# A change to a kernel

A Trainium2 kernel in Tile. Each change is traced through the code before it is run; then its result is given, and at the end why.

## The inputs

From the reference program:

~~~python
D_MODEL = 1024
BATCH = 1
SEQ = 512
DEPTH = 1
DEC_BATCH = 1
DEC_SEQ = 32
PAST_LEN = 512
CHUNK = 64
RET_HEADS = 4
RET_QK_DIM = 256
RET_V_DIM = D_MODEL // RET_HEADS
RET_QK_WIDTH = RET_HEADS * RET_QK_DIM
RET_WIDTH = RET_HEADS * RET_V_DIM
SB_HEADS = 8
SB_HEAD_DIM = D_MODEL // SB_HEADS
SB_WIDTH = SB_HEADS * SB_HEAD_DIM
SB_BLOCK = 128
D_FF = 4 * D_MODEL
ROPE_BASE = 10000.0
EPS = 1e-6
IN_WIDTHS = (RET_QK_WIDTH, RET_QK_WIDTH, RET_WIDTH, RET_WIDTH,
             SB_WIDTH, SB_WIDTH, SB_WIDTH, D_MODEL, D_MODEL)
IN_WIDTH = sum(IN_WIDTHS)
kernel_name = "retention_stickbreaking_parallel_streaming_step"
_first_inputs = setup_inputs
_narrow_inputs = setup_inputs
_drawn_inputs = setup_inputs
def setup_inputs(seed: int = 0) -> dict:
    key = jax.random.key(seed)
    ks = jax.random.split(key, 16)
    f32 = jnp.float32
    nrm = lambda k, shape, s: jax.random.normal(k, shape, f32) * s
    return {
        "x_prompt": nrm(ks[0], (BATCH, SEQ, D_MODEL), 1.0),
        "x_sample": nrm(ks[1], (DEC_BATCH, DEC_SEQ, D_MODEL), 1.0),
        "cache_sb_k": nrm(ks[2], (DEPTH, DEC_BATCH, PAST_LEN, SB_HEADS, SB_HEAD_DIM), 1.0),
        "cache_sb_v": nrm(ks[3], (DEPTH, DEC_BATCH, PAST_LEN, SB_HEADS, SB_HEAD_DIM), 1.0),
        "state_ret": nrm(ks[4], (DEPTH, DEC_BATCH, RET_HEADS, RET_QK_DIM, RET_V_DIM), 0.5),
        "norm_mix_w": 1.0 + nrm(ks[5], (DEPTH, D_MODEL), 0.01),
        "w_in": nrm(ks[6], (DEPTH, D_MODEL, IN_WIDTH), D_MODEL ** -0.5),
        "ret_norm_w": 1.0 + nrm(ks[7], (DEPTH, RET_HEADS, RET_V_DIM), 0.01),
        "sb_q_norm_w": 1.0 + nrm(ks[8], (DEPTH, SB_HEAD_DIM), 0.01),
        "sb_k_norm_w": 1.0 + nrm(ks[9], (DEPTH, SB_HEAD_DIM), 0.01),
        "w_out": nrm(ks[10], (DEPTH, D_MODEL, D_MODEL), D_MODEL ** -0.5),
        "norm_mlp_w": 1.0 + nrm(ks[11], (DEPTH, D_MODEL), 0.01),
        "w_up": nrm(ks[12], (DEPTH, D_MODEL, D_FF), D_MODEL ** -0.5),
        "w_down": nrm(ks[13], (DEPTH, D_FF, D_MODEL), D_FF ** -0.5),
    }
def setup_inputs(seed=0):
    import zlib
    import numpy as np
    out = dict(_first_inputs(seed))
    spreads = {}
    factors = {}
    for name, (base, spread) in spreads.items():
        noise = np.random.default_rng([zlib.crc32(name.encode()), seed]).standard_normal(out[name].shape)
        drawn = base * np.exp(spread * noise) if base else spread * noise
        out[name] = __import__('jax').numpy.asarray(drawn.astype(out[name].dtype))
    for name, factor in factors.items():
        out[name] = (out[name] * factor).astype(out[name].dtype)
    return out
def setup_inputs(seed=0):
    out = dict(_narrow_inputs(seed))
    wider = {'norm_mix_w': 4.05,
     'ret_norm_w': 12.0,
     'sb_q_norm_w': 12.0,
     'sb_k_norm_w': 5.63,
     'norm_mlp_w': 7.31}
    for name, times in wider.items():
        mean = out[name].mean()
        out[name] = (mean + times * (out[name] - mean)).astype(out[name].dtype)
    return out
def setup_inputs(seed=0):
    import zlib
    import numpy as np
    out = dict(_drawn_inputs(seed))
    spreads = {}
    factors = {'sb_q_norm_w': 2.767}
    for name, (base, spread) in spreads.items():
        noise = np.random.default_rng([zlib.crc32(name.encode()), seed]).standard_normal(out[name].shape)
        drawn = base * np.exp(spread * noise) if base else spread * noise
        out[name] = __import__('jax').numpy.asarray(drawn.astype(out[name].dtype))
    for name, factor in factors.items():
        out[name] = (out[name] * factor).astype(out[name].dtype)
    return out
~~~

## The kernel

This version passes the check below. Lines that stand in the diff are not repeated here, as marked.

~~~python
from contextlib import ExitStack
import numpy as np
import concourse.bass as bass
import concourse.tile as tile
from concourse import mybir
from concourse._compat import with_exitstack
F32 = mybir.dt.float32
F32R = mybir.dt.float32r
BF16 = mybir.dt.bfloat16
AF = mybir.ActivationFunctionType
ALU = mybir.AluOpType
PSUM = bass.MemoryType.PSUM
D = 1024
SEQ = 512
DEC = 32
NT = SEQ + DEC
HT = NT // 2
PAST = 512
CHUNK = 64
NH = 4
NSB = 8
KD = 8
EPS = 1e-6
NEG = -1e30
P = 128
PIECES = {0: (0, 0, 512), 1: (1, 0, 384), 3: (1, 384, 128), 2: (2, 0, 256)}
BANKS = ((0, 512), (512, 512), (1024, 256))
PACKED = 1280
C_COS, C_SIN, C_TRI, C_ID, C_MP, C_MS, C_QD, C_DS, C_END = np.cumsum(
    [0, NT, NT, P, P, P, DEC, NH * DEC, NH * DEC]
).tolist()
def constants():
    lg = np.log1p(-np.exp2(-5.0 - np.arange(NH))).astype(np.float32).astype(np.float64)
    pos = np.concatenate([np.arange(SEQ), PAST + DEC - 1 - np.arange(DEC)]).astype(np.float32)
    half = P
    inv = np.float32(10000.0) ** (-np.arange(half, dtype=np.float32) / np.float32(half))
    ang = (inv[:, None] * pos[None, :]).astype(np.float32).astype(np.float64)
    c = np.zeros((P, C_END), np.float32)
    c[:, C_COS:C_SIN] = np.cos(ang)
    c[:, C_SIN:C_TRI] = np.sin(ang)
    k, q = np.arange(P)[:, None], np.arange(P)[None, :]
    c[:, C_TRI:C_ID] = np.where(k >= q, -1.0, 0.0)
    c[:, C_ID:C_MP] = np.eye(P)
    c[:, C_MP:C_MS] = np.where(k < q, 0.0, NEG)
    i, j = (np.arange(P) % DEC)[:, None], np.arange(DEC)[None, :]
    c[:, C_MS:C_QD] = np.where(j > i, 0.0, NEG)
    js = np.arange(DEC)
    scale = 256.0 ** -0.5
    for h in range(NH):
        c[:, C_QD + h * DEC : C_QD + (h + 1) * DEC] = np.exp(lg[h] * (DEC - js))[None]
        c[:DEC, C_DS + h * DEC : C_DS + (h + 1) * DEC] = scale * np.exp(lg[h] * np.abs(js[:, None] - js[None, :]))
    dm = np.zeros((NH, P, SEQ), np.float32)
    dec = np.zeros((NH, P, NT), np.float32)
    jj, ii = np.arange(P)[:, None], np.arange(SEQ)[None, :]
    for h in range(NH):
        dm[h] = np.where(jj // CHUNK <= ii // CHUNK, scale * np.exp(lg[h] * np.abs(ii - jj)), 0.0)
        dec[h, :, :SEQ] = scale * np.exp(lg[h] * (SEQ - 1 - np.arange(SEQ)))[None]
        dec[h, :, SEQ:] = scale * np.exp(lg[h] * js)[None]
    g32 = [float(np.exp(lg[h] * DEC)) for h in range(NH)]
    return c, dm, dec, g32
@with_exitstack
def trunk(ctx: ExitStack, tc: tile.TileContext, a: dict, g32):
    nc = tc.nc
# ... lines 64 to 71 stand in the diff
        return ps_a.tile([P, 512], F32, tag="at", name="at")
    n_loaded = [0]
    def load_w():
# ... lines 75 to 81 stand in the diff
        return hi, lo
# ... lines 83 to 107 stand in the diff
    ones = const.tile([P, P], F32, tag="ones", name="ones")
    V.memset(ones, 1.0)
    def vec(name):
        return a[name].rearrange("(k p) -> p k", p=P)
    ident = cst[:, C_ID:C_MP]
    epsb = const.tile([P, 1], F32, tag="epsb", name="epsb")
    V.memset(epsb, EPS)
    def rstd_parts(mk, sums, n, cols):
        y = mk()
        y2 = mk()
        for ps, c0, w in sums:
            S.activation(y[:, c0 : c0 + w], ps, AF.Ln, scale=1.0 / n, bias=epsb)
        S.activation(y[:, :cols], y[:, :cols], AF.Exp, scale=-0.5)
        S.activation(y2[:, :cols], y[:, :cols], AF.Square)
        for ps, c0, w in sums:
            V.scalar_tensor_tensor(
                y2[:, c0 : c0 + w], ps, n * EPS, y2[:, c0 : c0 + w], op0=ALU.add, op1=ALU.mult
            )
        V.scalar_tensor_tensor(
# ... lines 127 to 184 stand in the diff
        id_b = c2.tile([P, P], BF16, tag="id_b", name="id_b")
        mp_b = c2.tile([P, P], BF16, tag="mp_b", name="mp_b")
        ms_b = c2.tile([P, DEC], BF16, tag="ms_b", name="ms_b")
        one_row = c2.tile([P, NT], F32, tag="one_row", name="one_row")
        tri = cst[:, C_TRI:C_ID]
        V.memset(neg1, -1.0)
        V.memset(one_row, 1.0)
        V.tensor_copy(tri_r, tri)
        V.tensor_copy(neg1_r, neg1)
        V.tensor_copy(id_b, ident)
        V.tensor_copy(mp_b, cst[:, C_MP:C_MS])
# ... lines 196 to 202 stand in the diff
            S.copy(two(raw), ps)
            sq = tmp()
            S.activation(two(sq), ps, AF.Square)
            sums = []
            for h in range(2):
                b = bank()
                T.matmul(b[:, :HT], ones, sq[:, h * HT : (h + 1) * HT], start=True, stop=True)
# ... lines 210 to 227 stand in the diff
                z.append(bank())
            e = bigp.tile([P, PACKED], F32, tag="e", name="e", bufs=2)
            for bi, blocks in enumerate(((0,), (1, 3), (2,))):
                for n, b in enumerate(blocks):
                    _, c0, w = PIECES[b]
                    T.matmul(
                        z[bi][:, c0 : c0 + w], k[:, b * P : (b + 1) * P], q[:, b * P : SEQ],
                        start=(n == 0), stop=False, skip_group_check=True,
                    )
                    T.matmul(
                        z[bi][:, c0 : c0 + P], id_b, mp_b, start=False, stop=True, skip_group_check=True
                    )
                o, w = BANKS[bi]
                S.activation(e[:, o : o + w], z[bi][:, :w], AF.Abs)
            S.activation(e, e, AF.Exp, scale=-1.0)
            S.activation(e, e, AF.Ln, bias=1.0)
            for bi, (o, w) in enumerate(BANKS):
                V.scalar_tensor_tensor(
                    e[:, o : o + w], z[bi][:, :w], 0.0, e[:, o : o + w], op0=ALU.max, op1=ALU.add
                )
            sh = bigp.tile([P, PACKED], F32R, tag="sh", name="sh")
            sl = bigp.tile([P, PACKED], F32R, tag="sl", name="sl")
            V.tensor_copy(sh, e)
            V.tensor_tensor(sl, e, sh.bitcast(F32), op=ALU.subtract)
            w_t = bigp.tile([P, PACKED], F32, tag="e", name="w_t", bufs=2)
            for bi, blocks in enumerate(((0,), (1, 3), (2,))):
                for b in blocks:
                    _, c0, w = PIECES[b]
                    for b2 in range(b, 4):
                        bb, cc, w2 = PIECES[b2]
                        o2 = BANKS[bb][0] + cc
                        out = z[bi][:, c0 + (b2 - b) * P : c0 + w]
                        last = b2 == 3
                        if b2 == 3:
                            T.matmul(
                                out, tri if b == b2 else neg1, e[:, o2 : o2 + w2],
                                start=False, stop=last, skip_group_check=True,
                            )
                        else:
                            m = tri_r if b == b2 else neg1_r
                            for s in (sh, sl):
                                T.matmul(
                                    out, m, s[:, o2 : o2 + w2], start=False, stop=last, skip_group_check=True
                                )
                o, w = BANKS[bi]
                S.activation(w_t[:, o : o + w], z[bi][:, :w], AF.Exp)
            ob = bank()
            for b in range(4):
                bb, cc, w = PIECES[b]
                o = BANKS[bb][0] + cc
                T.matmul(
                    ob[:, b * P :], vt[:, b, :], w_t[:, o : o + w], start=(b == 0), stop=(b == 3),
                    skip_group_check=True,
# ... lines 281 to 288 stand in the diff
            )
            W0 = HT - DEC
            z = [bank(), bank()]
            T.matmul(z[0][:, :DEC], id_b, ms_b, start=True, stop=False, skip_group_check=True)
            for j in range(4):
                h = 4 * g + j
                T.matmul(
                    z[0][j * DEC : (j + 1) * DEC, :DEC], qs[:, h, :], ks[:, h, :],
                    start=False, stop=True, skip_group_check=True,
                )
            for j in range(4):
                T.matmul(
                    z[0][j * DEC : (j + 1) * DEC, DEC:HT], qs[:, 4 * g + j, :], kc[:, j, :W0],
                    start=False, stop=True, skip_group_check=True,
                )
            for j in range(4):
                T.matmul(
                    z[1][j * DEC : (j + 1) * DEC, :HT], qs[:, 4 * g + j, :], kc[:, j, W0:],
                    start=True, stop=True, skip_group_check=True,
                )
            e = tmp()
            for i in range(2):
                S.activation(e[:, i * HT : (i + 1) * HT], z[i][:, :HT], AF.Abs)
            S.activation(e, e, AF.Exp, scale=-1.0)
            S.activation(e, e, AF.Ln, bias=1.0)
            for i in range(2):
                c = slice(i * HT, (i + 1) * HT)
                V.scalar_tensor_tensor(e[:, c], z[i][:, :HT], 0.0, e[:, c], op0=ALU.max, op1=ALU.add)
            cum = tmp()
            V.tensor_tensor_scan(cum, one_row, e, 0.0, op0=ALU.mult, op1=ALU.add)
            for i in range(2):
                c = slice(i * HT, (i + 1) * HT)
                V.tensor_tensor(cum[:, c], z[i][:, :HT], cum[:, c], op=ALU.subtract)
            S.activation(cum, cum, AF.Exp)
            b = bank()
            for m in range(4):
                T.transpose(b[:, m * P : (m + 1) * P], cum[:, DEC + m * P : DEC + (m + 1) * P], ident)
# ... lines 326 to 332 stand in the diff
            for m in range(5):
                for j in range(4):
                    o = ob[j * DEC : (j + 1) * DEC, :P]
                    if m < 4:
                        T.matmul(
                            o, wt[:, m, j * DEC : (j + 1) * DEC], vc[:, m, j, :],
                            start=(m == 0), stop=False, skip_group_check=True,
                        )
                    else:
                        T.matmul(
# ... lines 343 to 349 stand in the diff
            V.tensor_copy(s_all[:, 4 * g : 4 * g + 4, SEQ:], b[:, :P].rearrange("p (h i) -> p h i", h=4))
        def rope(tag):
            cos, sin = two(cst[:, C_COS:C_SIN]), two(cst[:, C_SIN:C_TRI])
            x1 = qkp.tile([P, NT], F32, tag=f"{tag}1", name=f"{tag}1", bufs=1)
            x2 = qkp.tile([P, NT], F32, tag=f"{tag}2", name=f"{tag}2", bufs=1)
            ps = gemm(H)
            V.tensor_tensor(two(x1), ps, cos, op=ALU.mult)
            V.tensor_tensor(two(x2), ps, sin, op=ALU.mult)
            ps = gemm(H)
            t1, t2 = tmp(), tmp()
            V.tensor_tensor(two(t1), ps, sin, op=ALU.mult)
            V.tensor_tensor(two(t2), ps, cos, op=ALU.mult)
            V.tensor_tensor(x1, x1, t1, op=ALU.subtract)
            V.tensor_tensor(x2, x2, t2, op=ALU.add)
            return x1, x2
        def retention(h, q, k, vt, vsamp):
            dm = bigp.tile([P, SEQ], F32, tag="dm", name="dm")
            G.dma_start(out=dm, in_=a["dm"][h])
            dec = bigp.tile([P, NT], F32, tag="dec", name="dec")
            G.dma_start(out=dec, in_=a["dec"][h])
            sc = bigp.tile([P, 2, 256], F32, tag="sc", name="sc")
            G.dma_start(out=sc, in_=a["state"][h].rearrange("(d p) e -> p d e", p=P))
            pt = bigp.tile([P, PACKED], F32, tag="e", name="pt", bufs=2)
            for bi, blocks in enumerate(((0,), (1, 3), (2,))):
                b_ = bank()
                for n, b in enumerate(blocks):
                    _, c0, w = PIECES[b]
                    for d in range(2):
                        T.matmul(
                            b_[:, c0 : c0 + w], k[d][:, b * P : (b + 1) * P], q[d][:, b * P : SEQ],
                            start=(n == 0 and d == 0), stop=(d == 1), skip_group_check=True,
                        )
                for b in blocks:
                    _, c0, w = PIECES[b]
                    o = BANKS[bi][0] + c0
                    V.tensor_tensor(pt[:, o : o + w], b_[:, c0 : c0 + w], dm[:, :w], op=ALU.mult)
            raw = [tmp(), tmp()]
            sq = [tmp(), tmp()]
            for ei in range(2):
                ob = bank()
                for b in range(4):
                    bb, cc, w = PIECES[b]
                    o = BANKS[bb][0] + cc
                    T.matmul(
                        ob[:, b * P :], vt[:, b, ei * P : (ei + 1) * P], pt[:, o : o + w],
                        start=(b == 0), stop=(b == 3), skip_group_check=True,
                    )
                S.copy(raw[ei][:, :SEQ], ob)
                S.activation(sq[ei][:, :SEQ], ob, AF.Square)
            V.tensor_tensor(sq[0][:, :SEQ], sq[0][:, :SEQ], sq[1][:, :SEQ], op=ALU.add)
            b_ = bank()
            T.matmul(b_, ones, sq[0][:, :SEQ], start=True, stop=True)
            u = rstd_parts(tmp, [(b_, 0, SEQ)], 256, SEQ)
            for ei in range(2):
                V.scalar_tensor_tensor(
                    r_all[:, 2 * h + ei, :SEQ], raw[ei][:, :SEQ], nw[:, 2, 2 * h + ei : 2 * h + ei + 1],
                    u[:, :SEQ], op0=ALU.mult, op1=ALU.mult,
                )
# ... lines 408 to 416 stand in the diff
                )
            ob = bank()
# ... lines 419 to 427 stand in the diff
            S.activation(st[:, 2:3], st[:, 1:2], AF.Square)
            V.scalar_tensor_tensor(
                st[:, 2:3], st[:, 0:1], 256 * EPS, st[:, 2:3], op0=ALU.add, op1=ALU.mult
            )
            V.scalar_tensor_tensor(
                st[:, 3:4], st[:, 2:3], 3.0 * 256, st[:, 1:2], op0=ALU.subtract, op1=ALU.mult
            )
            V.tensor_scalar(so, ob[:DEC, :256], st[:, 3:4], None, op0=ALU.mult)
            b_ = bank()
            for ei in range(2):
                T.transpose(b_[:, ei * DEC : (ei + 1) * DEC], so[:, ei * P : (ei + 1) * P], ident[:DEC, :DEC])
            for ei in range(2):
                V.tensor_scalar(
                    r_all[:, 2 * h + ei, SEQ:], b_[:, ei * DEC : (ei + 1) * DEC],
                    nw[:, 2, 2 * h + ei : 2 * h + ei + 1], None, op0=ALU.mult,
                )
            kd = [tmp(), tmp()]
            for d in range(2):
                V.tensor_tensor(kd[d], k[d], dec, op=ALU.mult)
            sb_ = bank()
            for m in range(4):
# ... lines 449 to 455 stand in the diff
                        sb_[:, d * 256 : (d + 1) * 256], kt[:, d * P : (d + 1) * P], vt[:, m, :],
                        start=(m == 0 and d == 0), stop=(m == 3), skip_group_check=True,
                    )
            so_p = bigp.tile([P, 512], F32, tag="so_p", name="so_p")
            S.copy(so_p, sb_)
            G.dma_start(out=a["o_sp"][h].rearrange("(d p) e -> p d e", p=P), in_=so_p.rearrange("p (d e) -> p d e", d=2))
# ... lines 462 to 468 stand in the diff
                T.matmul(
                    sb_[:, d * 256 : (d + 1) * 256], kt[:, d * P : (d + 1) * P], vsamp,
                    start=(d == 0), stop=True, skip_group_check=True,
                )
            scf = sc.rearrange("p d e -> p (d e)")
            V.scalar_tensor_tensor(scf, scf, g32[h], sb_, op0=ALU.mult, op1=ALU.add)
            G.dma_start(out=a["o_ss"][h].rearrange("(d p) e -> p d e", p=P), in_=sc)
        for c in range(NH):
            for h in (2 * c, 2 * c + 1):
                k = qkp.tile([P, NT], F32, tag="k", name="k")
                sb_qk(1, k)
                G.dma_start(out=a["o_k"][h], in_=k)
                V.tensor_copy(ks[:, h, :], k[:, SEQ:])
# ... lines 482 to 506 stand in the diff
        S.activation(two(sg), ps, AF.Sigmoid)
        V.tensor_tensor(two(g), ps, two(sg), op=ALU.mult)
        ps = gemm(H)
        sa = tmp()
        S.activation(two(sa), ps, AF.Sigmoid)
        V.tensor_tensor(g, g, sa, op=ALU.mult)
        ps = gemm(H)
        sb = tmp()
        S.activation(two(sb), ps, AF.Sigmoid)
        V.tensor_tensor(g, g, r_all[:, t, :], op=ALU.mult)
        V.tensor_tensor(sb, sb, s_all[:, t, :], op=ALU.mult)
        V.tensor_tensor(g, g, sb, op=ALU.add)
# ... lines 519 to 537 stand in the diff
        for t in range(KD):
            ps = gemm((f_hi, f_lo))
            r = tmp()
            S.activation(two(r), ps, AF.Relu)
            u = tmp()
# ... lines 543 to 561 stand in the diff
    return np.ascontiguousarray(w.transpose(0, 3, 2, 1, 4)).reshape(-1, P, KD * P)
def kernel(**inputs):
    import concourse.bacc as bacc
    from concourse.bass_utils import run_bass_kernel_spmd
    x = {n: np.asarray(v) for n, v in inputs.items()}
    cst, dm, dec, g32 = constants()
    w_in = _tiles(x["w_in"][0])
# ... lines 569 to 578 stand in the diff
    ws += list(_tiles(x["w_out"][0]))
    wu, wd = _tiles(x["w_up"][0]), _tiles(x["w_down"][0])
    for g in range(5):
        if g < 4:
            ws += list(wu[8 * g : 8 * g + 8])
        if g > 0:
            ws += list(wd[8 * g - 8 : 8 * g])
    tok = np.concatenate([x["x_prompt"][0], x["x_sample"][0][::-1]], 0)
    arrays = {
        "w": np.stack(ws),
        "x": np.ascontiguousarray(tok.T).reshape(KD, P, NT),
        "kc": np.ascontiguousarray(x["cache_sb_k"][0, 0, ::-1].transpose(1, 2, 0)),
        "vc": np.ascontiguousarray(x["cache_sb_v"][0, 0, ::-1]).reshape(PAST, D),
        "state": np.ascontiguousarray(x["state_ret"][0, 0]),
        "norm_mix_w": x["norm_mix_w"][0],
        "norm_mlp_w": x["norm_mlp_w"][0],
        "ret_norm_w": x["ret_norm_w"][0].reshape(-1),
        "sb_q_norm_w": x["sb_q_norm_w"][0],
        "sb_k_norm_w": x["sb_k_norm_w"][0],
        "cst": cst,
        "dm": dm,
        "dec": dec,
    }
    outs = {
        "o_y": (KD, P, NT),
        "o_k": (NSB, P, NT),
        "o_v": (NSB, P, NT),
        "o_sp": (NH, 256, 256),
        "o_ss": (NH, 256, 256),
    }
    nc = bacc.Bacc("TRN2", target_bir_lowering=False, num_devices=1)
    aps, feed = {}, {}
    for n, v in arrays.items():
        feed[f"in_{n}"] = np.ascontiguousarray(v)
        aps[n] = nc.dram_tensor(f"in_{n}", v.shape, mybir.dt.from_np(v.dtype), kind="ExternalInput").ap()
    for n, s in outs.items():
        aps[n] = nc.dram_tensor(n, s, F32, kind="ExternalOutput").ap()
    with tile.TileContext(nc) as tc:
        trunk(tc, aps, g32)
    r = run_bass_kernel_spmd(nc, [feed], core_ids=[0]).results[0]
    def rows(v):
        v = np.asarray(v).reshape(D, NT).T
        return np.ascontiguousarray(v[:SEQ]), np.ascontiguousarray(v[SEQ:][::-1])
    yp, ys = rows(r["o_y"])
    kp, ks = rows(r["o_k"])
    vp, vs = rows(r["o_v"])
    return (
        yp.reshape(1, SEQ, D),
        ys.reshape(1, DEC, D),
        kp.reshape(1, 1, SEQ, NSB, P),
        vp.reshape(1, 1, SEQ, NSB, P),
        np.asarray(r["o_sp"]).reshape(1, 1, NH, 256, 256),
        ks.reshape(1, 1, DEC, NSB, P),
        vs.reshape(1, 1, DEC, NSB, P),
        np.asarray(r["o_ss"]).reshape(1, 1, NH, 256, 256),
    )
~~~

## The check

Each version is built for the chip and then run in the instruction-level simulator with its race detector on. The run must end, and the outputs must be finite and agree with the reference within bounds. A version can fail by a data race, a semaphore race, a deadlock, NaN or inf, wrong values, a read of memory that it has not written, or a refusal by the build. The simulator fills memory that was never written with NaN and refuses most reads of bytes that still belong to an earlier tile. Tile gives a tile its slot at its first write; tiles of one tag take their slots in the order in which the code first writes them, while other ready work may be reordered; a deadlock over slots is found when the kernel is built.

## Change 1, to the kernel above

~~~diff
--- before.py
+++ after.py
@@ -64,8 +64,11 @@
     V, S, T, G = nc.vector, nc.scalar, nc.tensor, nc.gpsimd
     const = ctx.enter_context(tc.tile_pool(name="const", bufs=1))
     wp = ctx.enter_context(tc.tile_pool(name="wp", bufs=2))
+    tp = ctx.enter_context(tc.tile_pool(name="tp", bufs=6))
     ps_m = ctx.enter_context(tc.tile_pool(name="ps_m", bufs=2, space=PSUM))
     ps_a = ctx.enter_context(tc.tile_pool(name="ps_a", bufs=4, space=PSUM))
+    def tmp():
+        return tp.tile([P, NT], F32, tag="tmp", name="tmp")
     def two(t):
         return t.rearrange("p (a b) -> p a b", a=2)
     def bank():
@@ -75,7 +78,12 @@
         i = n_loaded[0]
         n_loaded[0] += 1
         raw = wp.tile([P, KD * P], F32, tag="raw", name="raw")
-        nc.sync.dma_start(out=raw, in_=a["w"][i])
+        if i < 2:
+            for d in range(2):
+                c = slice(d * 512, (d + 1) * 512)
+                nc.sync.dma_start(out=raw[:, c], in_=a["w"][i][:, c])
+        else:
+            nc.sync.dma_start(out=raw, in_=a["w"][i])
         hi = wp.tile([P, KD, P], F32R, tag="whi", name="whi")
         lo = wp.tile([P, KD, P], F32R, tag="wlo", name="wlo")
         split(raw, hi.rearrange("p k c -> p (k c)"), lo.rearrange("p k c -> p (k c)"))
@@ -83,25 +91,30 @@
     def split(src, hi, lo):
         S.copy(hi, src)
         V.tensor_tensor(lo, src, hi.bitcast(F32), op=ALU.subtract)
-    def gemm(x, halves_first=False):
+    def products(ps, w, x, k, h):
+        for wi, xi in ((0, 0), (0, 1), (1, 0)):
+            T.matmul(
+                ps[h], w[wi][:, k, :], x[xi][:, k, h * HT : (h + 1) * HT],
+                start=(k == 0 and wi == 0 and xi == 0), stop=(k == KD - 1 and wi == 1),
+            )
+    def halves_of(ps):
+        return ps[:, 0, :HT], ps[:, 1, :HT]
+    def gemm(x, by_halves=False):
         w = load_w()
         ps = ps_m.tile([P, 2, 512], F32, tag="mm", name="mm")
-        order = [(k, h) for h in range(2) for k in range(KD)] if halves_first else None
-        if order is None:
+        halves = halves_of(ps)
+        if by_halves:
+            for h in range(2):
+                for k in range(KD):
+                    products(halves, w, x, k, h)
+        else:
             for k in range(KD):
                 for wi, xi in ((0, 0), (0, 1), (1, 0)):
                     for h in range(2):
                         T.matmul(
-                            ps[:, h, :HT], w[wi][:, k, :], x[xi][:, k, h * HT : (h + 1) * HT],
+                            halves[h], w[wi][:, k, :], x[xi][:, k, h * HT : (h + 1) * HT],
                             start=(k == 0 and wi == 0 and xi == 0), stop=(k == KD - 1 and wi == 1),
                         )
-        else:
-            for k, h in order:
-                for wi, xi in ((0, 0), (0, 1), (1, 0)):
-                    T.matmul(
-                        ps[:, h, :HT], w[wi][:, k, :], x[xi][:, k, h * HT : (h + 1) * HT],
-                        start=(k == 0 and wi == 0 and xi == 0), stop=(k == KD - 1 and wi == 1),
-                    )
         return ps[:, :, :HT]
     cst = const.tile([P, C_END], F32, tag="cst", name="cst")
     nw = const.tile([P, 4, KD], F32, tag="nw", name="nw")
@@ -127,58 +140,114 @@
             y2[:, :cols], y2[:, :cols], 3.0 * n, y[:, :cols], op0=ALU.subtract, op1=ALU.mult
         )
         return y2
-    def rms_tokens(pool, xs, tmp, w_col, hi, lo):
-        acc = None
+    def sum_squares(xs):
+        acc = tp.tile([P, NT], F32, tag="acc", name="acc", bufs=1)
         for k in range(KD):
-            sq = tmp()
-            S.activation(sq, xs[k], AF.Square)
-            if acc is None:
-                acc = sq
+            if k == 0:
+                S.activation(acc, xs[k], AF.Square)
             else:
-                V.tensor_tensor(acc, acc, sq, op=ALU.add)
+                sq = tmp()
+                S.activation(sq, xs[k], AF.Square)
+                G.tensor_tensor(acc, acc, sq, op=ALU.add)
         sums = []
         for h in range(2):
             b = bank()
             T.matmul(b[:, :HT], ones, acc[:, h * HT : (h + 1) * HT], start=True, stop=True)
             sums.append((b[:, :HT], h * HT, HT))
-        u = rstd_parts(tmp, sums, D, NT)
-        for k in range(KD):
-            h = tmp()
-            V.scalar_tensor_tensor(h, xs[k], nw[:, w_col, k : k + 1], u, op0=ALU.mult, op1=ALU.mult)
-            split(h, hi[:, k, :], lo[:, k, :])
+        return sums
+    def split_scaled(x, w, hi, lo):
+        V.tensor_scalar(hi, x, w, None, op0=ALU.mult)
+        V.scalar_tensor_tensor(lo, x, w, hi.bitcast(F32), op0=ALU.mult, op1=ALU.subtract)
     S.preload_act_table_set("natural_log_exp_and_others")
     hp = ctx.enter_context(ExitStack())
-    rs = hp.enter_context(tc.tile_pool(name="rs", bufs=1, side="right"))
     hpool = hp.enter_context(tc.tile_pool(name="hpool", bufs=1, side="right"))
     h_hi = hpool.tile([P, KD, NT], F32R, tag="h_hi", name="h_hi")
     h_lo = hpool.tile([P, KD, NT], F32R, tag="h_lo", name="h_lo")
-    r_all = rs.tile([P, KD, NT], F32, tag="r_all", name="r_all")
-    s_all = rs.tile([P, KD, NT], F32, tag="s_all", name="s_all")
-    with tc.tile_pool(name="xin", bufs=1) as xp, tc.tile_pool(name="xtmp", bufs=4) as xt:
+    H = (h_hi, h_lo)
+    at = ctx.enter_context(ExitStack())
+    c2 = at.enter_context(tc.tile_pool(name="c2", bufs=1))
+    sm = at.enter_context(tc.tile_pool(name="sm", bufs=1))
+    bigp = at.enter_context(tc.tile_pool(name="bigp", bufs=1))
+    qkp = at.enter_context(tc.tile_pool(name="qkp", bufs=2))
+    vs = c2.tile([DEC, NSB, P], F32, tag="vs", name="vs")
+    def v_tokens(ps, vt, c0, vsamp, u=None):
+        raw = tmp()
+        for h, p in enumerate(ps):
+            c = slice(h * HT, (h + 1) * HT)
+            if u is None:
+                S.copy(raw[:, c], p)
+            else:
+                V.scalar_tensor_tensor(raw[:, c], p, -1.0 / (2 * D), u[:, c], op0=ALU.mult, op1=ALU.mult)
+        b = bank()
+        for m in range(4):
+            T.transpose(b[:, m * P : (m + 1) * P], raw[:, m * P : (m + 1) * P], ident)
+        S.copy(vt[:, :, c0 : c0 + P], b.rearrange("p (m c) -> p m c", m=4))
+        b = bank()
+        T.transpose(b[:DEC, :P], raw[:, SEQ:], ident)
+        S.copy(vsamp, b[:DEC, :P])
+        return raw
+    def sb_value_tile():
+        return qkp.tile([P, 4, P], F32, tag="vt", name="vt")
+    def ret_value_tiles():
+        rv = qkp.tile([P, 4, 256], F32, tag="rv", name="rv")
+        rvs = qkp.tile([DEC, 256], F32, tag="rvs", name="rvs")
+        return rv, rvs
+    with tc.tile_pool(name="xin", bufs=1, side="right") as xp:
         xs = []
+        x_hi = xp.tile([P, KD, NT], F32R, tag="x_hi", name="x_hi")
+        x_lo = xp.tile([P, KD, NT], F32R, tag="x_lo", name="x_lo")
+        w_raw = xp.tile([P, KD], F32, tag="w_raw", name="w_raw")
+        G.dma_start(out=w_raw, in_=vec("norm_mix_w"))
+        w = []
         for k in range(KD):
             t = xp.tile([P, NT], F32, tag=f"x{k}", name=f"x{k}")
             nc.sync.dma_start(out=t, in_=a["x"][k])
             xs.append(t)
+            split_scaled(t, w_raw[:, k : k + 1], x_hi[:, k, :], x_lo[:, k, :])
+            if k < 2:
+                w.append(load_w())
+        G.dma_start(out=cst, in_=a["cst"])
         G.dma_start(out=nw[:, 0, :], in_=vec("norm_mix_w"))
         G.dma_start(out=nw[:, 1, :], in_=vec("norm_mlp_w"))
         G.dma_start(out=nw[:, 2, :], in_=vec("ret_norm_w"))
         G.dma_start(out=nw[:, 3, 0:1], in_=a["sb_q_norm_w"].rearrange("(k p) -> p k", p=P))
         G.dma_start(out=nw[:, 3, 1:2], in_=a["sb_k_norm_w"].rearrange("(k p) -> p k", p=P))
-        V.tensor_scalar(nw[:, 0:2, :], nw[:, 0:2, :], -1.0 / (2 * D), None, op0=ALU.mult)
+        V.tensor_scalar(nw[:, 0, :], nw[:, 0, :], -1.0 / (2 * D), None, op0=ALU.mult)
         V.tensor_scalar(nw[:, 2, :], nw[:, 2, :], -1.0 / 512, None, op0=ALU.mult)
         V.tensor_scalar(nw[:, 3, 0:1], nw[:, 3, 0:1], -(128.0 ** -0.5) / 256, None, op0=ALU.mult)
         V.tensor_scalar(nw[:, 3, 1:2], nw[:, 3, 1:2], -1.0 / 256, None, op0=ALU.mult)
-        G.dma_start(out=cst, in_=a["cst"])
-        rms_tokens(xp, xs, lambda: xt.tile([P, NT], F32, tag="xt", name="xt"), 0, h_hi, h_lo)
-    H = (h_hi, h_lo)
-    with ExitStack() as at:
-        c2 = at.enter_context(tc.tile_pool(name="c2", bufs=1))
-        tp = at.enter_context(tc.tile_pool(name="tp", bufs=6))
-        bigp = at.enter_context(tc.tile_pool(name="bigp", bufs=1))
-        qkp = at.enter_context(tc.tile_pool(name="qkp", bufs=2))
-        def tmp():
-            return tp.tile([P, NT], F32, tag="tmp", name="tmp")
+        X = (x_hi, x_lo)
+        ps = []
+        for i in range(4):
+            if i < 2:
+                ps.append(halves_of(ps_m.tile([P, 2, 512], F32, tag="mm", name="mm")))
+            else:
+                ps.append(tuple(bank()[:, :HT] for h in range(2)))
+        for i in range(0, 4, 2):
+            if i:
+                w += [load_w(), load_w()]
+            for k in range(KD):
+                for j in range(i, i + 2):
+                    for h in range(2):
+                        products(ps[j], w[j], X, k, h)
+        u = rstd_parts(tmp, sum_squares(xs), D, NT)
+        for k in range(KD):
+            h = tmp()
+            V.scalar_tensor_tensor(h, xs[k], nw[:, 0, k : k + 1], u, op0=ALU.mult, op1=ALU.mult)
+            split(h, h_hi[:, k, :], h_lo[:, k, :])
+        vt0, vt1 = sb_value_tile(), sb_value_tile()
+        rv0, rvs0 = ret_value_tiles()
+        raw = v_tokens(ps[0], vt0, 0, vs[:, 0, :], u)
+        G.dma_start(out=a["o_v"][0], in_=raw)
+        raw = v_tokens(ps[1], vt1, 0, vs[:, 1, :], u)
+        G.dma_start(out=a["o_v"][1], in_=raw)
+        for ei in range(2):
+            v_tokens(ps[2 + ei], rv0, ei * P, rvs0[:, ei * P : (ei + 1) * P], u)
+    rs = hp.enter_context(tc.tile_pool(name="rs", bufs=1, side="right"))
+    r_all = rs.tile([P, KD, NT], F32, tag="r_all", name="r_all")
+    s_all = rs.tile([P, KD, NT], F32, tag="s_all", name="s_all")
+    with at:
+        kvp = hp.enter_context(tc.tile_pool(name="kvp", bufs=1, side="right"))
         tri_r = c2.tile([P, P], F32R, tag="tri_r", name="tri_r")
         neg1 = c2.tile([P, P], F32, tag="neg1", name="neg1")
         neg1_r = c2.tile([P, P], F32R, tag="neg1_r", name="neg1_r")
@@ -196,7 +265,6 @@
         V.tensor_copy(ms_b, cst[:, C_MS:C_QD])
         qs = c2.tile([P, NSB, DEC], F32, tag="qs", name="qs")
         ks = c2.tile([P, NSB, DEC], F32, tag="ks", name="ks")
-        vs = c2.tile([DEC, NSB, P], F32, tag="vs", name="vs")
         def sb_qk(w_col, out):
             ps = gemm(H)
             raw = tmp()
@@ -210,18 +278,6 @@
                 sums.append((b[:, :HT], h * HT, HT))
             u = rstd_parts(tmp, sums, P, NT)
             V.scalar_tensor_tensor(out, raw, nw[:, 3, w_col : w_col + 1], u, op0=ALU.mult, op1=ALU.mult)
-        def v_tokens(vt, c0, vsamp):
-            ps = gemm(H)
-            raw = tmp()
-            S.copy(two(raw), ps)
-            b = bank()
-            for m in range(4):
-                T.transpose(b[:, m * P : (m + 1) * P], raw[:, m * P : (m + 1) * P], ident)
-            S.copy(vt[:, :, c0 : c0 + P], b.rearrange("p (m c) -> p m c", m=4))
-            b = bank()
-            T.transpose(b[:DEC, :P], raw[:, SEQ:], ident)
-            S.copy(vsamp, b[:DEC, :P])
-            return raw
         def stick_breaking(h, q, k, vt):
             z = []
             for bi in range(3):
@@ -281,8 +337,8 @@
                 )
             S.copy(s_all[:, h, :SEQ], ob)
         def stick_breaking_sample(g):
-            kc = bigp.tile([P, 4, PAST], F32, tag="kc", name="kc")
-            vc = bigp.tile([P, 4, 4, P], F32, tag="vc", name="vc")
+            kc = kvp.tile([P, 4, PAST], F32, tag="kc", name="kc")
+            vc = kvp.tile([P, 4, 4, P], F32, tag="vc", name="vc")
             G.dma_start(out=kc, in_=a["kc"][4 * g : 4 * g + 4].rearrange("h p k -> p h k"))
             G.dma_start(
                 out=vc, in_=a["vc"][:, 4 * g * P : (4 * g + 4) * P].rearrange("(m p) (h e) -> p m h e", p=P, h=4)
@@ -326,7 +382,7 @@
             b2 = bank()
             T.transpose(b2[:DEC, :P], cum[:, :DEC], ident)
             wt = tp.tile([P, 4, P], F32, tag="tmp", name="wt")
-            wn = tp.tile([DEC, P], F32, tag="wn", name="wn", bufs=1)
+            wn = sm.tile([DEC, P], F32, tag="wn", name="wn", bufs=1)
             S.copy(wt.rearrange("p m c -> p (m c)"), b)
             S.copy(wn, b2[:DEC, :P])
             ob = bank()
@@ -343,7 +399,7 @@
                             o, wn[:, j * DEC : (j + 1) * DEC], vs[:, 4 * g + j, :],
                             start=False, stop=True, skip_group_check=True,
                         )
-            os_ = tp.tile([P, P], F32, tag="os", name="os", bufs=1)
+            os_ = sm.tile([P, P], F32, tag="os", name="os", bufs=1)
             S.copy(os_, ob[:, :P])
             b = bank()
             T.transpose(b[:, :P], os_, ident)
@@ -408,9 +464,9 @@
             b_ = bank()
             for d in range(2):
                 T.matmul(b_[:DEC, :DEC], k[d][:, SEQ:], q[d][:, SEQ:], start=(d == 0), stop=(d == 1))
-            pd = tp.tile([DEC, DEC], F32, tag="pd", name="pd", bufs=1)
+            pd = sm.tile([DEC, DEC], F32, tag="pd", name="pd", bufs=1)
             V.tensor_tensor(pd, b_[:DEC, :DEC], cst[:DEC, C_DS + h * DEC : C_DS + (h + 1) * DEC], op=ALU.mult)
-            qd = tp.tile([P, 2, DEC], F32, tag="qd", name="qd", bufs=1)
+            qd = sm.tile([P, 2, DEC], F32, tag="qd", name="qd", bufs=1)
             for d in range(2):
                 V.tensor_tensor(
                     qd[:, d, :], q[d][:, SEQ:], cst[:, C_QD + h * DEC : C_QD + (h + 1) * DEC], op=ALU.mult
@@ -419,9 +475,9 @@
             for d in range(2):
                 T.matmul(ob[:DEC, :256], qd[:, d, :], sc[:, d, :], start=(d == 0), stop=False)
             T.matmul(ob[:DEC, :256], pd, vsamp, start=False, stop=True)
-            so = tp.tile([DEC, 256], F32, tag="so", name="so", bufs=1)
-            junk = tp.tile([DEC, 256], F32, tag="junk", name="junk", bufs=1)
-            st = tp.tile([DEC, 4], F32, tag="st", name="st", bufs=1)
+            so = sm.tile([DEC, 256], F32, tag="so", name="so", bufs=1)
+            junk = sm.tile([DEC, 256], F32, tag="junk", name="junk", bufs=1)
+            st = sm.tile([DEC, 4], F32, tag="st", name="st", bufs=1)
             S.activation(junk, ob[:DEC, :256], AF.Square, accum_out=st[:, 0:1])
             S.activation(st[:, 1:2], st[:, 0:1], AF.Ln, scale=1.0 / 256, bias=epsb[:DEC])
             S.activation(st[:, 1:2], st[:, 1:2], AF.Exp, scale=-0.5)
@@ -449,7 +505,7 @@
                 b_ = bank()
                 for d in range(2):
                     T.transpose(b_[:, d * P : (d + 1) * P], kd[d][:, m * P : (m + 1) * P], ident)
-                kt = tp.tile([P, 256], F32, tag="kt", name="kt", bufs=2)
+                kt = sm.tile([P, 256], F32, tag="kt", name="kt", bufs=2)
                 S.copy(kt, b_[:, :256])
                 for d in range(2):
                     T.matmul(
@@ -462,7 +518,7 @@
             b_ = bank()
             for d in range(2):
                 T.transpose(b_[:DEC, d * P : (d + 1) * P], kd[d][:, SEQ:], ident)
-            kt = tp.tile([DEC, 256], F32, tag="kts", name="kts", bufs=1)
+            kt = sm.tile([DEC, 256], F32, tag="kts", name="kts", bufs=1)
             S.copy(kt, b_[:DEC, :256])
             sb_ = bank()
             for d in range(2):
@@ -482,25 +538,29 @@
                 q = qkp.tile([P, NT], F32, tag="q", name="q")
                 sb_qk(0, q)
                 V.tensor_copy(qs[:, h, :], q[:, SEQ:])
-                vt = qkp.tile([P, 4, P], F32, tag="vt", name="vt")
-                raw = v_tokens(vt, 0, vs[:, h, :])
-                G.dma_start(out=a["o_v"][h], in_=raw)
+                if c == 0:
+                    vt = (vt0, vt1)[h]
+                else:
+                    vt = sb_value_tile()
+                    raw = v_tokens(halves_of(gemm(H)), vt, 0, vs[:, h, :])
+                    G.dma_start(out=a["o_v"][h], in_=raw)
                 stick_breaking(h, q, k, vt)
             if c % 2:
                 stick_breaking_sample(c // 2)
             kr = rope("rk")
             qr = rope("rq")
-            rv = qkp.tile([P, 4, 256], F32, tag="rv", name="rv")
-            rvs = qkp.tile([DEC, 256], F32, tag="rvs", name="rvs")
-            for ei in range(2):
-                v_tokens(rv, ei * P, rvs[:, ei * P : (ei + 1) * P])
+            if c == 0:
+                rv, rvs = rv0, rvs0
+            else:
+                rv, rvs = ret_value_tiles()
+                for ei in range(2):
+                    v_tokens(halves_of(gemm(H)), rv, ei * P, rvs[:, ei * P : (ei + 1) * P])
             retention(c, qr, kr, rv, rvs)
-    mp = ctx.enter_context(tc.tile_pool(name="mp", bufs=1))
-    tp = ctx.enter_context(tc.tile_pool(name="tp2", bufs=6))
-    def tmp():
-        return tp.tile([P, NT], F32, tag="tmp2", name="tmp2")
-    m_hi = mp.tile([P, KD, NT], F32R, tag="m_hi", name="m_hi")
-    m_lo = mp.tile([P, KD, NT], F32R, tag="m_lo", name="m_lo")
+    yp = ctx.enter_context(tc.tile_pool(name="yp", bufs=1))
+    mp = ctx.enter_context(ExitStack())
+    mpool = mp.enter_context(tc.tile_pool(name="mpool", bufs=1))
+    m_hi = mpool.tile([P, KD, NT], F32R, tag="m_hi", name="m_hi")
+    m_lo = mpool.tile([P, KD, NT], F32R, tag="m_lo", name="m_lo")
     for t in range(KD):
         sg, g = tmp(), tmp()
         ps = gemm(H)
@@ -519,19 +579,24 @@
         split(g, m_hi[:, t, :], m_lo[:, t, :])
     S.preload_act_table_set("natural_log_exp_and_others")
     hp.close()
-    yp = ctx.enter_context(tc.tile_pool(name="yp", bufs=1))
+    fp = ctx.enter_context(tc.tile_pool(name="fp", bufs=1, side="right"))
+    up = ctx.enter_context(tc.tile_pool(name="up", bufs=2, side="right"))
+    f_hi = fp.tile([P, KD, NT], F32R, tag="f_hi", name="f_hi")
+    f_lo = fp.tile([P, KD, NT], F32R, tag="f_lo", name="f_lo")
     x2 = []
     for t in range(KD):
-        x = yp.tile([P, NT], F32, tag=f"y{t}", name=f"y{t}")
+        x = yp.tile([P, NT], F32, tag=f"x{t}", name=f"x{t}")
         G.dma_start(out=x, in_=a["x"][t])
         x2.append(x)
     for t in range(KD):
         ps = gemm((m_hi, m_lo))
         V.tensor_tensor(two(x2[t]), ps, two(x2[t]), op=ALU.add)
-    f_hi = yp.tile([P, KD, NT], F32R, tag="f_hi", name="f_hi")
-    f_lo = yp.tile([P, KD, NT], F32R, tag="f_lo", name="f_lo")
-    rms_tokens(yp, x2, tmp, 1, f_hi, f_lo)
-    up = ctx.enter_context(tc.tile_pool(name="up", bufs=2, side="right"))
+        split_scaled(x2[t], nw[:, 1, t : t + 1], f_hi[:, t, :], f_lo[:, t, :])
+    mp.close()
+    r2 = yp.tile([P, NT], F32, tag="r2", name="r2")
+    S.activation(r2, rstd_parts(tmp, sum_squares(x2), D, NT), AF.Square, scale=1.0 / (2 * D))
+    accp = ctx.enter_context(tc.tile_pool(name="accp", bufs=1))
+    y = [accp.tile([P, NT], F32, tag=f"y{t}", name=f"y{t}") for t in range(KD)]
     def up_group():
         u_hi = up.tile([P, KD, NT], F32R, tag="u_hi", name="u_hi")
         u_lo = up.tile([P, KD, NT], F32R, tag="u_lo", name="u_lo")
@@ -543,19 +608,28 @@
             V.scalar_tensor_tensor(two(u), ps, 0.0, two(r), op0=ALU.max, op1=ALU.mult)
             split(u, u_hi[:, t, :], u_lo[:, t, :])
         return u_hi, u_lo
-    def down_group(u, last):
+    def down_group(u, g):
         for t in range(KD):
-            ps = gemm(u)
-            V.tensor_tensor(two(x2[t]), ps, two(x2[t]), op=ALU.add)
-            if last:
-                nc.sync.dma_start(out=a["o_y"][t], in_=x2[t])
+            ps = gemm(u, by_halves=(g == 3 and t == KD - 1))
+            if g == 0:
+                S.copy(two(y[t]), ps)
+                continue
+            if g < 3:
+                V.tensor_tensor(two(y[t]), ps, two(y[t]), op=ALU.add)
+                continue
+            for h, p in enumerate(halves_of(ps)):
+                c = slice(h * HT, (h + 1) * HT)
+                V.tensor_tensor(y[t][:, c], p, y[t][:, c], op=ALU.add)
+                V.tensor_tensor(y[t][:, c], y[t][:, c], r2[:, c], op=ALU.mult)
+                V.tensor_tensor(y[t][:, c], y[t][:, c], x2[t][:, c], op=ALU.add)
+                nc.sync.dma_start(out=a["o_y"][t][:, c], in_=y[t][:, c])
     prev = None
     for g in range(4):
         u = up_group()
         if prev is not None:
-            down_group(prev, False)
+            down_group(prev, g - 1)
         prev = u
-    down_group(prev, True)
+    down_group(prev, 3)
 def _tiles(w):
     r, c = w.shape
     w = w.reshape(r // D, KD, P, c // P, P)
@@ -569,10 +643,11 @@
     part = [w_in[8 * i : 8 * i + 8] for i in range(9)]
     rq, rk, rv, rg, sq, sk, sv, ga, gb = part
     ws = []
+    ws += [sv[0], sv[1], rv[0], rv[1]]
     for c in range(NH):
         for h in (2 * c, 2 * c + 1):
-            ws += [sk[h], sq[h], sv[h]]
-        for p in (rk, rq, rv):
+            ws += [sk[h], sq[h], sv[h]][: 2 if c == 0 else 3]
+        for p in (rk, rq, rv)[: 2 if c == 0 else 3]:
             ws += [p[2 * c], p[2 * c + 1]]
     for t in range(KD):
         ws += [rg[t], ga[t], gb[t]]
~~~

### Trace

1. The hunks, in order.
- Pools: `tp` (bufs=6) and `tmp()` move to the top, beside `ps_m` (bufs=2) and `ps_a` (bufs=4).
- `load_w`: weights 0 and 1 arrive as two column halves.
- `gemm`: `products` and `halves_of` are split out, with `by_halves`.
- `rms_tokens` becomes `sum_squares` (tag `acc`, GpSimd adds) and `split_scaled`.
- Prologue: `c2`, `sm`, `bigp`, `qkp` open early; `v_tokens` takes `ps` and `u`; `xin` goes right with `x_hi`, `x_lo`, `w_raw`; four products of unnormalised X are held in PSUM (2 of tag `mm`, 4 banks of tag `at`).
- `rs` and `kvp` open after `xin`; `kc`, `vc` move to `kvp`; small tiles move to `sm`.
- Head loop: c == 0 uses the precomputed values; `ws` is reordered.
- Tail: `yp`, `mpool`, `fp`, `up`, `accp`; the second norm is deferred into `r2`.

2. Pool nesting. Left order is const, wp, tp, c2, sm, bigp, qkp. `with at:` closes the last four in reverse, and no other left pool opens in between. Right order is hpool, xin (closed by its `with`), rs, kvp; `hp.close()` unwinds kvp, rs, hpool. Later `mp.close()` removes mpool above yp before `accp` opens. Stack order holds.

3. Space in the prologue, bytes per partition.
- const: cst 1760*4 = 7040, nw 128, ones 512, epsb padded to 32: 7712.
- wp: 3*4096*2 = 24576. tp: 6*2176 + acc 2176 = 15232.
- c2: vs 4096, tri_r, neg1, neg1_r 1536, id_b and mp_b 512, ms_b 64, one_row 2176, qs and ks 2048: 10432.
- sm: wn 512, os 512, pd 128, qd 256, so 1024, junk 1024, st 32, kt 2048, kts 1024: 6560.
- bigp: e 10240, sh and sl 10240, dm 2048, dec 2176, sc 2048, so_p 2048: 28800.
- qkp: k and q 8704, vt 4096, rv 8192, rvs 2048, four rope tiles 8704: 31744.
- Left 125056. Right: hpool 34816 plus xin (34816 + 17408 + 32 = 52256) = 87072.
- Total 212128. The Trainium skill's SBUF page gives 224 KiB less 16 KiB of descriptor scratch, 212992. It fits with 864 bytes over, unless the builder reserves something further.
- After xin: right is 34816 + 34816 + 16384 = 86016, smaller. Tail with mpool open: 47520 + 19584 + 34816 + 104448 = 206368. Fits.

4. Operands. `G.tensor_tensor(acc, acc, sq, ...)` has SBUF operands only, so the ban on GpSimd touching PSUM is kept. `V.scalar_tensor_tensor(raw[:, c], p, -1.0 / (2 * D), u[:, c], ...)` has one PSUM tensor input. `split_scaled` reads SBUF only, and `w_raw` is loaded by `G.dma_start(out=w_raw, ...)` before its first read. These are legal.

5. Weights order. Loads 0 to 3 must be sv[0], sv[1], rv[0], rv[1]: `ws += [sv[0], sv[1], rv[0], rv[1]]`. For c == 0 the loop lists sk, sq per head, then rk and rq pairs, dropping sv and rv with `[: 2 if c == 0 else 3]`; the kernel skips the same gemms. With `wp` bufs=2, loads 2 and 3 come after the products using w[0] and w[1] in code, so no slot cycle arises in wp. The counts agree.

6. PSUM slots in the prologue. `ps_m` has two slots of two banks and `ps_a` four of one bank: 4 + 4 = 8, the whole of PSUM. The list `ps` is built for i = 0..3. For i = 0, 1 it takes `ps_m.tile(...)`, both `mm` slots. For i = 2, 3 it takes `tuple(bank()[:, :HT] for h in range(2))`, which is 2 * 2 = 4 tiles of tag `at`.

7. First writes of tag `at`. `tile()` takes no slot; the write does. Trip i = 0 of `for i in range(0, 4, 2)` writes ps[0] and ps[1] only. Trip i = 2, k = 0 runs `products(ps[j], w[j], X, k, h)` with j = 2, h = 0 and 1, then j = 3, h = 0 and 1. So the first four writes of the tag are ps[2][0], ps[2][1], ps[3][0], ps[3][1]. All four slots are taken, and k = 1..7 accumulates into them.

8. Next use of the tag. `u = rstd_parts(tmp, sum_squares(xs), D, NT)` follows. Inside `sum_squares`, for h = 0, `b = bank()` and `T.matmul(b[:, :HT], ones, acc[...], start=True, stop=True)` is the fifth first write of `at`; h = 1 is the sixth. Is any of the first four released without these? The only readers of ps[2] and ps[3] are in `v_tokens(ps[2 + ei], rv0, ei * P, rvs0[...], u)`, whose evacuation is `V.scalar_tensor_tensor(raw[:, c], p, -1.0 / (2 * D), u[:, c], ...)`. That reads `u`.

9. Following the dependency. `u` is `y2` of `rstd_parts`; its `S.activation(y[:, c0 : c0 + w], ps, AF.Ln, ...)` reads the fifth and sixth tiles. So: the matmul of the sums waits for a free `at` slot; the slot frees after the read of a ps[2] or ps[3] bank; that read waits for `u`; `u` waits for the matmul of the sums. The cycle closes.

10. Can reordering break it? The work feeding the sums (`acc`) is ready early, and a scheduler could prefer to run the sums before the products of trip i = 2. But tiles of one tag are first written in code order, so the fifth tile cannot take a slot ahead of the first four. Can another pool serve? `bank()` always names `ps_a`, tag `at`, and `ps_a` still has `bufs=4` in the context lines. Does ps[0] help? Its readers free `mm` slots only, and they too read `u`. No path breaks the cycle.

11. A second shortage lies behind it: `v_tokens(ps[0], ...)` itself needs `b = bank()` for its transposes, while ps[2] and ps[3] are read later. Had the sums been available, that would also wait on four occupied slots, though there the `raw` writes of ps[2] could run ahead.

12. tag `tmp`: seven `sq` tiles are freed by the GpSimd adds; y is freed after `y2`; u holds one slot while h and raw rotate over the others. No cycle there.

13. The tail, briefly. `f_hi`, `f_lo` hold x2 scaled by the norm weight without the reciprocal root. Relu squared carries the factor squared, and `r2` is `AF.Square` of the parts with scale 1/(2D), multiplied in before `x2` is added. `nw[:, 1, :]` is accordingly left unscaled. `y[t]` is written by `S.copy` at g = 0 before the adds. `down_group(prev, g - 1)` gives 0, 1, 2 and then 3. This is consistent.

14. Weighing. Space fits by 864 bytes in the computed sum, leaving a small chance of a refusal before scheduling. The slot cycle of steps 7 to 10 is certain on every schedule, because the four banks of `at` are held for readers that need `u`, and `u` needs two more banks of `at`. The forecast is a deadlock over the PSUM slots, found when the kernel is built.

Verdict before the run: it deadlocks (chance of passing: 3 in 100).

### Result

The version deadlocked.

~~~text
DeadlockException: Deadlock detected!
Tile dm_2266 (needed by I-2267, InstDMACopy from kernel.py::423) is waiting for a slot of tag 'dm' (without tag= or offset=, a tile's tag is its name) of pool 'bigp' (bufs=1); all of that tag's slots are held by dm_1157.
Tile dec_2268 (needed by I-2269, InstDMACopy from kernel.py::425) is waiting for a slot of tag 'dec' (without tag= or offset=, a tile's tag is its name) of pool 'bigp' (bufs=1); all of that tag's slots are held by dec_1159.
Tile sc_2270 (needed by I-2271, InstDMACopy from kernel.py::427) is waiting for a slot of tag 'sc' (without tag= or offset=, a tile's tag is its name) of pool 'bigp' (bufs=1); all of that tag's slots are held by sc_1161.
Tile at_391 (needed by I-392, InstMatmult from kernel.py::155) is waiting for a slot of tag 'at' (without tag= or offset=, a tile's tag is its name) of pool 'ps_a' (bufs=4); all of that tag's slots are held by at_160, at_161, at_162, at_163.
Tile raw_919 (needed by I-920, InstDMACopy from kernel.py::86) is waiting for a slot of tag 'raw' (without tag= or offset=, a tile's tag is its name) of pool 'wp' (bufs=2); all of that tag's slots are held by raw_717, raw_793.
Tile whi_719 (needed by I-721, InstTensorCopy from kernel.py::92) is waiting for a slot of tag 'whi' (without tag= or offset=, a tile's tag is its name) of pool 'wp' (bufs=2); all of that tag's slots are held by whi_518, whi_594.
If the tiles on a line above must be live at the same time, raise bufs= for their tag or give some of them another tag.
  line 691, in kernel: with tile.TileContext(nc) as tc:
~~~

## Trying a fix

Steps 7 to 10 found it: at_391 is likely the first sum bank, and at_160 to at_163 are `ps[2]` and `ps[3]`, filling bufs=4. `u` must be computed before trip i = 2; step 11's shortage calls for evacuating those banks first.

~~~diff
--- before.py
+++ after.py
@@ -226,4 +226,5 @@
         for i in range(0, 4, 2):
             if i:
+                u = rstd_parts(tmp, sum_squares(xs), D, NT)
                 w += [load_w(), load_w()]
             for k in range(KD):
@@ -231,5 +232,4 @@
                     for h in range(2):
                         products(ps[j], w[j], X, k, h)
-        u = rstd_parts(tmp, sum_squares(xs), D, NT)
         for k in range(KD):
             h = tmp()
@@ -238,10 +238,10 @@
         vt0, vt1 = sb_value_tile(), sb_value_tile()
         rv0, rvs0 = ret_value_tiles()
+        for ei in range(2):
+            v_tokens(ps[2 + ei], rv0, ei * P, rvs0[:, ei * P : (ei + 1) * P], u)
         raw = v_tokens(ps[0], vt0, 0, vs[:, 0, :], u)
         G.dma_start(out=a["o_v"][0], in_=raw)
         raw = v_tokens(ps[1], vt1, 0, vs[:, 1, :], u)
         G.dma_start(out=a["o_v"][1], in_=raw)
-        for ei in range(2):
-            v_tokens(ps[2 + ei], rv0, ei * P, rvs0[:, ei * P : (ei + 1) * P], u)
     rs = hp.enter_context(tc.tile_pool(name="rs", bufs=1, side="right"))
     r_all = rs.tile([P, KD, NT], F32, tag="r_all", name="r_all")
~~~

The two sums now take the first `at` slots and are released by `u`, which no longer waits for `ps[2]` or `ps[3]`. Reading `ps[2]` first frees two banks before any transpose asks for one. `u` holds one of six `tmp` slots longer, which the products do not use. The SBUF sum is unchanged, with about 700 bytes spare. A fault that the deadlock hid, in the deferred norm of the tail, remains the main risk. Chance of passing: 85 in 100.

The patched version passed the check.

The run confirms the cure for the check; the patched version was not run on a chip. Counted from the hunk headers, kernel.py::155 in the message is the `T.matmul` of `sum_squares`, so at_391 is the first sum bank. All four held accumulators stay, but the `ps[3]` products now wait for banks that the sums release, so some overlap goes. "`u` must be computed before trip i = 2" is too strong: holding fewer `at` banks across the sums would also do. The `v_tokens` reorder is not proven needed, since step 11 allows the `raw` writes to run ahead.

## Why change 1 failed

The slot rule of the check decides the case: tiles of one tag are first written in code order, so the sums could not go ahead of the held accumulators, however early `acc` was ready. In the kernel before the change, `rms_tokens` took its two banks while no `at` tile was held across it, and every product with a `w_in` tile took the normalised `H`.

On a chip. The build stops while the instructions are being ordered, so no program exists and nothing reaches a chip.

The trace in hindsight. The forecast was right, by the true cause. Steps 7 to 9 decided it, and step 10 closed the reordering escape. Steps 7, 8, 9 and 10 hold, and the space of step 3 recounts correctly: 125056 + 87072 = 212128, about 700 below about 212,800.

Step 14's doubt about space is settled by the patched version, which keeps the same pools and tags. Whether step 11's second shortage would have stopped the build is not settled: the patched version reads `ps[2]` and `ps[3]` before the transposes of `ps[0]`, so the old order was not run with early sums. No deciding step rested on left-out lines or a guess.

To carry over. When a change holds PSUM accumulators until a later scale factor is known, count the slots of their tag that remain while that factor is computed. If computing it first writes another tile of the same tag, later in the code than theirs, a tag filled by the held accumulators closes a cycle. The same holds for tiles held in SBUF.
